# A change to a kernel

A Trainium2 kernel in raw Bass. Each change is traced through the code before it is run; then its result is given, and at the end why.

## The inputs

From the reference program:

~~~python
D_MODEL = 1024
BATCH = 1
SEQ = 256
DEPTH = 2
DEC_BATCH = 8
DEC_SEQ = 1
PAST_LEN = 2048
PAGE_SIZE = 128
N_EVEN = (DEPTH + 1) // 2
N_ODD = DEPTH // 2
MIX_A = D_MODEL // 2
MIX_B = D_MODEL - MIX_A
HG_HEAD_DIM = 128
HG_HEADS = MIX_A // HG_HEAD_DIM
GDN_HEAD_DIM = 128
GDN_HEADS = MIX_B // GDN_HEAD_DIM
GDN_CONV = 4
POOL_WINDOWS = (2, 4, 8, 16)
POOL_GROUPS = len(POOL_WINDOWS)
POOL_GROUP_DIM = D_MODEL // POOL_GROUPS
POOL_BUF = max(POOL_WINDOWS) - 1
D_FF = ((8 * D_MODEL // 3 + 127) // 128) * 128
IN_EVEN = 4 * MIX_A + 4 * MIX_B + 2 * GDN_HEADS
HG_CHUNK = 32
GDN_CHUNK = 64
EPS = 1e-6
kernel_name = 'hybrid_hgrn2_gdn_pool_decoder_step'
~~~

The reference program's inputs, by name, type and shape:

~~~text
x_prompt: float32 [1, 256, 1024]
x_sample: float32 [8, 1, 1024]
state_hgrn: float32 [1, 8, 4, 128, 128]
state_gdn: float32 [1, 8, 4, 128, 128]
state_gdn_conv: float32 [1, 8, 3, 1536]
state_pool: float32 [1, 8, 15, 1024]
hgrn_lb: float32 [1, 512]
w_in_even: float32 [1, 1024, 4104]
hgrn_norm_w: float32 [1, 128]
gdn_conv_w: float32 [1, 4, 1536]
gdn_a_log: float32 [1, 4]
gdn_dt_bias: float32 [1, 4]
gdn_norm_w: float32 [1, 128]
w_out_even: float32 [1, 1024, 1024]
pool_w_in: float32 [1, 1024, 1024]
pool_w_group: float32 [1, 4, 256, 256]
pool_scale: float32 [1, 1024]
norm_ffn1: float32 [2, 1024]
ffn1_w_gate: float32 [2, 1024, 2816]
ffn1_w_up: float32 [2, 1024, 2816]
ffn1_w_down: float32 [2, 2816, 1024]
norm_mix: float32 [2, 1024]
norm_ffn2: float32 [2, 1024]
ffn2_w_gate: float32 [2, 1024, 2816]
ffn2_w_up: float32 [2, 1024, 2816]
ffn2_w_down: float32 [2, 2816, 1024]
final_norm: float32 [1024]
~~~

## The kernel

This version passes the check below. Parts that the changes do not touch are left out, as marked.

~~~python
from contextlib import ExitStack
import numpy as np
import concourse.bass as bass
from concourse import mybir
F32 = mybir.dt.float32
F32R = mybir.dt.float32r
BF16 = mybir.dt.bfloat16
U16 = mybir.dt.uint16
ALU = mybir.AluOpType
ACT = mybir.ActivationFunctionType
P = 128
EPS = 1e-6
PROMPT, NSAMP = 256, 8
TOK = PROMPT + NSAMP
CH = PROMPT // P
D, DFF = 1024, 2816
KD, KF = D // P, DFF // P
# ... lines 18 to 34 left out
FFN_SLOTS = NB * 4 + KF
PROJ = [10, 11, 8, 9, 12, 13, 2, 3, 0, 1, 4, 5, 6, 7, 14, 15]
WO = [(0, 0), (1, 0), (0, 1), (1, 1), (2, 0), (2, 1), (3, 0), (3, 1)]
S_FFN = [0, FFN_SLOTS + 40, 2 * FFN_SLOTS + 40, 3 * FFN_SLOTS + 48]
S_PROJ = FFN_SLOTS
S_WOUT = S_PROJ + 32
# ... lines 41 to 43 left out
C_NORM, C_SCALE, C_CONV, C_HGN, C_GDN, NPAR = 0, 56, 64, 112, 113, 114
def build(nc, A, O_):
# ... lines 46 to 53 left out
    with ctx:
# ... lines 55 to 61 left out
        x = sb("x", [P, KD, TOK])
        hn = sb("hn", [P, KD, TOK])
        rstd = sb("rstd", [P, TOK])
# ... lines 65 to 70 left out
        par = sb("par", [P, NPAR])
        eps = sb("eps", [P, 1])
        WAB = sb("WAB", [P, KD, 8])
        SEL = sb("SEL", [P, 4, NSAMP])
        ab8 = sb("ab8", [8, 8])
        with ExitStack() as ffn_space:
            x_hi = sb("x_hi", [P, KD, TOK], F32R, ffn_space)
            x_lo = sb("x_lo", [P, KD, TOK], F32R, ffn_space)
# ... lines 79 to 82 left out
        XH = sb("XH", [P, KD * TOK])
        XL = sb("XL", [P, KD * TOK])
        HS1, HS2, TOTS = XL[:, 0:512], XL[:, 512:1024], XL[:, 1024:2048]
        PT = sb("PT", [P, 32, TOK])
        C = sb("C", [P, CT, TOK])
        O = sb("O", [P, KD, TOK])
        DEC = sb("DEC", [P, 8, P])
        AT = sb("AT", [P, 8, P])
        with ExitStack() as xw_space:
            xw_hi = sb("xw_hi", [P, KD, TOK], F32R, xw_space)
            xw_lo = sb("xw_lo", [P, KD, TOK], F32R, xw_space)
# ... lines 94 to 97 left out
        XVK = sb("XVK", [P, 24, P])
# ... lines 99 to 105 left out
        PTf = PT[:, :, :].rearrange("p a b -> p (a b)")
# ... lines 107 to 112 left out
        def SV(j):
# ... lines 114 to 116 left out
            if j in (4, 5):
                return XH[:, (j - 4) * 1024:(j - 3) * 1024].rearrange("p (b n) -> p b n", n=P)
# ... lines 119 to 124 left out
        KVH = sb("KVH", [P, 2, 32], F32R)
# ... lines 126 to 136 left out
        GB = XVK[0:8, :, :].rearrange("p i n -> p (i n)")[:, 0:8 * TOK].rearrange("p (a t) -> p a t", a=8)
        ROWS2 = O[:, :, :].rearrange("p a b -> p (a b)")
        PBUFR = SBUFS[:, :, :, :].rearrange("p a b n -> p (a b n)")
        ps = ctx.enter_context(nc.psum_tensor("ps", [P, 8, 512], F32))
        psA = ps[:, 4:6, :].rearrange("p b (i n) -> p (b i) n", n=P)
        psC = ps[:, 0:2, :].rearrange("p b (i n) -> p (b i) n", n=P)
        psD = ps[:, 2:4, :].rearrange("p b (i n) -> p (b i) n", n=P)
        psB = ps[:, 6:8, :].rearrange("p b (i n) -> p (b i) n", n=P)
        psAf, psCf = [ps[:, b:b + 2, :].rearrange("p b n -> p (b n)") for b in (4, 0)]
# ... lines 146 to 157 stand in the diff
        def st(name):
            if name not in stage_sem:
                stage_sem[name] = sem(name)
            return stage_sem[name]
        prow = X[:, 0, :]
        rows = [(n_ffn1[0], 0), (n_mix[0], 1), (n_ffn2[0], 2), (n_ffn1[1], 3), (n_mix[1], 4), (n_ffn2[1], 5),
                (n_fin, 6), (pool_scale[0], 7)]
        block = ctx.enter_context(nc.Block())
# ... lines 166 to 171 stand in the diff
            return base if i is None else base + i * per
        def samples_stored(eng, bufs=range(6)):
            for r in bufs:
                eng.wait_ge(st(f"samp_out{r}"), 32 if r < 2 else 16)
        def mixer_space_free(eng):
            eng.wait_ge(st("stored"), 16 * 3)
            eng.wait_ge(st("hs2_out"), 16)
            samples_stored(eng)
        def half_cols(flat, l, side):
            return flat.rearrange("p (j two r) -> p j two r", two=2, r=1 << l)[:, :, side, :]
        @block.sync
        def _(sp):
# ... lines 184 to 212 left out
            for src, r in rows[4:]:
                sp.dma_start(prow[8 * r:8 * r + 8, :], src.rearrange("(k p) -> k p", p=P)).then_inc(par_in, 16)
            ffn(0)
            for n, b in enumerate(PROJ):
                for half in range(2):
                    load4(S_PROJ + 2 * n + half, cols(w_in[0], half, b * BLK))
            for q, (n, half) in enumerate(WO):
                load4(S_WOUT + q, cols(w_out[0], half, n * BLK))
            ffn(1)
            ffn(2)
            for q in range(8):
                load4(S_PIN + q, cols(pool_in[0], q % 2, (3 - q // 2) * BLK))
            ffn(3)
            for c in range(3):
                sp.wait_ge(st(f"y_ok{c % 2}"), c // 2 + 1)
                if c < CH:
                    sp.dma_start(y_prompt[0, c * P:(c + 1) * P, :], PTf[:, c * D:(c + 1) * D]).then_inc(st("y_out"), 16)
# ... lines 230 to 257 stand in the diff
            act.wait_ge(st("gb_u"), 1)
            A.activation(GB[:, 6, :], GB[:, 7, :], ACT.Sigmoid).then_inc(st("beta"), 1)
            link(A.activation(GB[:, 1, :], GB[:, 0, :], ACT.Abs))
            link(A.activation(GB[:, 3, :], GB[:, 1, :], ACT.Exp, scale=-1.0))
            A.activation(ab8[:, 2:3], ab8[:, 1:2], ACT.Exp)
            A.activation(GB[:, 4, :], GB[:, 3, :], ACT.Ln, bias=1.0).then_inc(st("gb_ln"), 1)
            slots(6, 10)
            tap0(0)
            slots(10, 14)
# ... lines 267 to 271 left out
            A.activation(hn[:, :, :], C[:, 0:8, :], ACT.Square).then_inc(st("norm_sq"), 1)
            slots(15, 16)
            act.wait_ge(st("tok_T"), 1)
            A.copy(SMALL[:, 0:32], ps[:, 6, 0:32]).then_inc(st("gb_tok"), 1)
# ... lines 276 to 279 left out
            A.copy(SMALL[:, 128:160], ps[:, 7, 32:64]).then_inc(st("bs"), 1)
# ... lines 281 to 302 left out
            act.wait_ge(p_ready, 10)
            act.wait_ge(st("conv"), 2)
            act.wait_ge(st("crow_T"), 1)
            qa, fa = PT[:, 0:4, :], PT[:, 4:8, :]
# ... lines 307 to 314 left out
            A.copy(VT[:, :, :], psB).then_inc(st("vt"), 1)
            slots(27, 28)
            A.activation(qpv, qa[:, :, 0:PROMPT], ACT.Silu)
            A.activation(SMALL[:, 224:256].rearrange("p (h b) -> p h b", h=4), qa[:, :, PROMPT:TOK],
                         ACT.Silu).then_inc(st("hg_in"), 1)
            slots(28, 31)
            act.wait_ge(st("hvt_T"), 1)
            act.wait_ge(st("hg_in"), 1)
            A.copy(HVT, psD).then_inc(st("hvt"), 1)
            act.wait_ge(st("samp_vn"), 1)
# ... lines 325 to 331 stand in the diff
                act.wait_ge(st("inv_x"), l)
                if l == 1:
# ... lines 334 to 339 stand in the diff
                    A.copy(KVH[:, 0, :], SMALL[:, 192:224])
                    A.copy(KVH[:, 1, :].rearrange("p (h b) -> p h b", h=4), PT[:, 8:12, PROMPT:TOK])\
                        .then_inc(st("kv_hi"), 1)
                if l == LEVELS - 1:
                    gates[1]()
                    act.wait_ge(st("gates"), 1)
                    A.activation(PT[:, 12:16, :], PT[:, 12:16, :], ACT.Identity, scale=par[:, C_HGN:C_HGN + 1])
                    A.activation(PT[:, 28:32, :], PT[:, 28:32, :], ACT.Identity, scale=par[:, C_GDN:C_GDN + 1])\
# ... lines 348 to 350 left out
                if l < LEVELS - 1:
                    act.wait_ge(st("inv_u"), l)
                    A.copy(U[:, :, :], psC).then_inc(st("inv"), 1)
            act.wait_ge(st("hkt_T"), 1)
            A.copy(HKT, psC).then_inc(st("hkt"), 1)
            act.wait_ge(st("hs1_mm"), 1)
            A.copy(HS1, ps[:, 2, :]).then_inc(st("hs1"), 1)
            act.wait_ge(st("s1_mm"), 1)
            A.copy(S1[:, :, :], psA[:, 0:4, :]).then_inc(st("s1"), 1)
            act.wait_ge(st("ho_mm"), 1)
            samples_stored(act, (2, 3))
            A.copy(O[:, 0:4, 0:PROMPT], psC.rearrange("p (h c) t -> p h (c t)", h=4)).then_inc(st("o_a"), 1)
# ... lines 363 to 365 left out
            A.activation(hn[:, 0:4, :], O[:, 0:4, :], ACT.Square).then_inc(st("norm_sq"), 1)
# ... lines 367 to 370 left out
            A.copy(O[:, 4:8, 0:P], psA[:, 0:4, :])
            A.copy(O[:, 4:8, P:2 * P], psA[:, 4:8, :]).then_inc(st("o_b"), 1)
            act.wait_ge(st("o_b"), 1)
            A.activation(hn[:, 4:8, :], O[:, 4:8, :], ACT.Square).then_inc(st("norm_sq"), 1)
# ... lines 375 to 377 left out
            for k in range(KD):
                if k % 4 == 0:
                    act.wait_ge(st("o_norm"), 2 * (k // 4) + 2)
                A.copy(x_hi[:, k, :], O[:, k, :]).then_inc(st("o_hi"), 1)
            for q in range(8):
                tick(S_WOUT + q)
                if q in (3, 4):
                    norm(2, range(2 * q - 6, 2 * q - 4))
            norm(2, range(4, 8))
        def odd_scalar(act, tick, norm, root):
            tick(S_PIN)
            root(4)
# ... lines 390 to 394 left out
            nc.scalar.copy(C[0:23, 0:4, 0:256], ps[0:23, 0:2, :].rearrange("p b (i n) -> p (b i) n", n=256))\
                .then_inc(st("prow"), 1)
            norm(5)
        @block.scalar
        def _(act):
            chain = [0]
            def link(ins):
                chain[0] += 1
                ins.then_inc(act_chain, 1)
                act.wait_ge(act_chain, chain[0])
            def tick(s, i=None):
                w = s + LEAD
                if w >= TOTAL:
                    return
                if w >= SPL:
                    act.wait_ge(used, v(w - SPL + 1, i, 8))
                act.wait_ge(raw_in[w % RAW], v(16 * (w // RAW + 1), i, 16 * 8 // RAW))
                nc.scalar.copy(w_hi[:, w % SPL, :], raw[:, w % RAW, :]).then_inc(hi_done, 1)
# ... lines 413 to 438 stand in the diff
                    act.wait_ge(gate_done, v(b + 1, i, 2))
                    if b:
                        act.wait_ge(prod_done, v(b, i, 2))
                    nc.scalar.activation(sg[:, :, :], pr[:, :, :], ACT.Silu).then_inc(silu_done, 1)
                def round_a(b, i=None):
                    act.wait_ge(prod_done, v(b + 1, i, 2))
                    f = 2 * (b - b0) if i is None else i * 4 + 2 * (b - b0)
                    nc.scalar.copy(a_hi[:, bass.ds(f, 2), :], pr[:, :, :]).then_inc(ahi_done, 1)
                def blk(b, i=None):
# ... lines 448 to 451 left out
                    else:
                        root(FFN_NORM[n])
# ... lines 454 to 471 left out
                norm(FFN_NORM[n] + 1)
                tick(s1 + KF - 1)
            for src, r in rows[:4]:
                act.dma_start(prow[8 * r:8 * r + 8, :], src.rearrange("(k p) -> k p", p=P)).then_inc(par_in, 16)
            for s in range(-LEAD, 0):
                tick(s)
            act.wait_ge(x_T, 3)
            nc.scalar.copy(par[:, :], ps[:, 7, 0:NPAR]).then_inc(st("par_ok"), 1)
            act.wait_ge(st("par_ok"), 1)
# ... lines 481 to 487 stand in the diff
            odd_scalar(act, tick, norm, root)
            act.wait_ge(st("stored"), 16 * 5)
            ffn(3)
            root(6)
            act.wait_ge(rstd_done, 7)
            for c in (0, 2):
                n = P if c < CH else NSAMP
                act.wait_ge(st("y_T"), c + 1)
# ... lines 496 to 506 stand in the diff
                    back = CONV - 1 - j
                    for c in range(c0, c0 + 4):
                        w = C_CONV + j * CT + c
                        ins = V.scalar_tensor_tensor(C[:, c, back:PROMPT], PT[:, 16 + c, 0:PROMPT - back],
                                                     par[:, w:w + 1], C[:, c, back:PROMPT], ALU.mult, ALU.add)
                    if j:
                        link(ins)
                return ins
            def evac(n):
                dve.wait_ge(used, S_PROJ + 2 * n + 2)
# ... lines 517 to 530 stand in the diff
            link(conv(4, 1))
            slots(6, 8)
            dve.wait_ge(st("gb_ln"), 1)
            link(V.tensor_tensor(GB[:, 2, :], GB[:, 2, :], GB[:, 4, :], ALU.add))
# ... lines 535 to 541 stand in the diff
                return par[:, C_CONV + j * CT:C_CONV + (j + 1) * CT].unsqueeze(2).broadcast_to([P, CT, NSAMP])
            cs = C[:, :, PROMPT:TOK]
            hist = CB[:, :, :].rearrange("p c (b r) -> p c b r", r=CONV - 1)
            tmp = SMALL[:, 256:256 + CT * NSAMP].rearrange("p (c b) -> p c b", c=CT)
            link(V.tensor_tensor(cs, PT[:, 16:28, PROMPT:TOK], wall(CONV - 1), ALU.mult))
            for j in range(CONV - 1):
                link(V.tensor_tensor(tmp, hist[:, :, :, j], wall(j), ALU.mult))
                ins = V.tensor_tensor(cs, cs, tmp, ALU.add)
# ... lines 550 to 556 stand in the diff
            V.tensor_copy(CROW[0:11, :].rearrange("p (b n) -> p b n", n=512), ps[0:11, 4:7, :]).then_inc(st("crow"), 1)
            slots(14, 16)
            dve.wait_ge(st("gb_tok"), 1)
            tokv = SMALL[:, 0:32].rearrange("p (c y j) -> p c y j", c=2, y=2)
            beta = SMALL[:, 56:64]
            V.tensor_copy(beta.rearrange("p (c h) -> p c h", c=2), tokv[:, :, 1, 4:8])
            link(V.tensor_scalar(SMALL[:, 72:80].rearrange("p (c h) -> p c h", c=2), tokv[:, :, 1, 4:8], -1.0,
                                 None, ALU.mult))
            dve.wait_ge(st("cum_mm"), 1)
# ... lines 566 to 578 left out
            link(V.tensor_tensor(AT[:, :, :], DEC[:, :, :], strict[:, :].unsqueeze(1).broadcast_to([P, 8, P]),
                                 ALU.mult))
            link(V.tensor_tensor(DEC[:, :, :], DEC[:, :, :], upper[:, :].unsqueeze(1).broadcast_to([P, 8, P]),
# ... lines 582 to 606 left out
            def kv_parts(y, keys, values):
# ... lines 608 to 610 left out
                hi = KVH[:, :, :].bitcast(F32)
                k3, v3 = KV3[:, 0], KV3[:, 1]
                V.tensor_copy(k3[:, 0:2, :], hi[:, 0, :].unsqueeze(1).broadcast_to([P, 2, 32]))
                V.tensor_copy(v3[:, 0:3:2, :], hi[:, 1, :].unsqueeze(1).broadcast_to([P, 2, 32]))
                V.tensor_tensor(hb(k3[:, 2, :]), keys, hb(hi[:, 0, :]), ALU.subtract)
                V.tensor_tensor(hb(v3[:, 1, :]), values, hb(hi[:, 1, :]), ALU.subtract).then_inc(st("kv3"), 1)
            def kv_rows(y):
# ... lines 618 to 620 left out
                V.tensor_tensor(KM[:, :, :], ps[0:96, 7, 256:384].unsqueeze(1).broadcast_to([96, HEADS, P]),
                                headm[:, :].unsqueeze(2).broadcast_to([96, HEADS, P]), ALU.mult)
                V.tensor_tensor(VM[:, :, :], ps[0:96, 7, 384:512].unsqueeze(1).broadcast_to([96, NSAMP, P]),
                                diagm[:, :].unsqueeze(2).broadcast_to([96, NSAMP, P]), ALU.mult)\
                    .then_inc(st("kv_rows"), 1)
            idb = ident[:, :].unsqueeze(1).broadcast_to([P, 8, P])
            def mask(m):
                return lvl[:, m, :].bitcast(U16).unsqueeze(1).broadcast_to([P, 8, P])
# ... lines 629 to 649 left out
            link(V.tensor_tensor(hb(tmp2), C[:, 8:12, smp], rd[:, :, :, 1], ALU.subtract))
# ... lines 651 to 655 left out
            def level_update(l):
# ... lines 657 to 665 left out
                    lb, rb = left, right
                else:
                    tv = tots[-1].rearrange("p (j two) -> p j two", two=2)
                    left, right, nxt = tv[:, :, 0], tv[:, :, 1], TOTS[:, off:off + n]
                    q4 = QP.rearrange("p (j two r) -> p j two r", two=2, r=half)[:, :, 1, :]
                    k4 = KS.rearrange("p (j two r) -> p j two r", two=2, r=half)[:, :, 0, :]
                    lb = left.unsqueeze(2).broadcast_to([P, n, half])
                    rb = right.unsqueeze(2).broadcast_to([P, n, half])
                V.tensor_tensor(q4, q4, lb, ALU.mult)
# ... lines 675 to 681 stand in the diff
            def merge(tile, m, l, side, flat):
                return V.copy_predicated(
                    tile.rearrange("p i (j two r) -> p i j two r", two=2, r=1 << l)[:, :, :, side, :],
                    halves(m, l, side),
                    flat.rearrange("p (i j two r) -> p i j two r", i=8, two=2, r=1 << l)[:, :, :, side, :])
            def new_state(j):
                dve.wait_ge(st("samp_dec"), j + 1)
                dve.wait_ge(st("samp_outer"), j + 1)
                V.tensor_tensor(SV(j), SV(j), psD, ALU.add).then_inc(st("samp_new"), 1)
            kv_rows(0)
            for r in range(LEVELS + 1):
# ... lines 693 to 712 left out
                if r == 1:
                    kv_parts(1, hb(SMALL[:, 192:224]), PT[:, 8:12, smp])
# ... lines 715 to 717 left out
            V.tensor_tensor(KT[:, :, :], psA, SMALL[:, 80:88].unsqueeze(2).broadcast_to([P, 8, P]), ALU.mult)\
                .then_inc(st("kt"), 1)
            dve.wait_ge(st("vn0_mm"), 1)
            V.tensor_tensor(VN[:, 0:4, :], psB[:, 0:4, :], beta[:, 0:4].unsqueeze(2).broadcast_to([P, 4, P]), ALU.mult)\
# ... lines 722 to 726 left out
            link(V.tensor_tensor(hb(WV[:, 4, :]), hb(ps[:, 7, 160:192]), PT[:, 8:12, smp], ALU.mult))
            V.tensor_tensor(O[:, 4:8, smp], rd[:, :, :, 0], hb(WV[:, 2, :]), ALU.add).then_inc(st("so"), 1)
            V.tensor_tensor(O[:, 0:4, smp], hb(ps[:, 7, 0:32]), hb(WV[:, 4, :]), ALU.add).then_inc(st("so"), 1)
            totc = tots[-1].rearrange("p (h c) -> p h c", h=4)[:, :, 1:2].broadcast_to([P, 4, P])
# ... lines 731 to 738 left out
            link(V.tensor_tensor(VN[:, 4:8, :], psA[:, 4:8, :],
                                 SMALL[:, 52:56].unsqueeze(2).broadcast_to([P, 4, P]), ALU.mult))
            V.tensor_tensor(VT[:, 4:8, :], VT[:, 4:8, :], VN[:, 4:8, :], ALU.subtract).then_inc(st("rhs1"), 1)
            dve.wait_ge(st("vn1_mm"), 1)
            dve.wait_ge(st("rhs1"), 1)
            V.tensor_tensor(VN[:, 4:8, :], psB[:, 0:4, :], beta[:, 4:8].unsqueeze(2).broadcast_to([P, 4, P]), ALU.mult)\
                .then_inc(st("vn1"), 1)
            link(V.tensor_tensor(S2[:, :, :], S1[:, :, :], SMALL[:, 68:72].unsqueeze(2).broadcast_to([P, 4, P]),
                                 ALU.mult))
            def gated(y):
                o, gate = O[:, 4 * y:4 * y + 4, :], PT[:, 12 + 16 * y:16 + 16 * y, :]
# ... lines 750 to 759 left out
                for k in range(4 * y, 4 * y + 4):
                    dve.wait_ge(st("o_hi"), k + 1)
                    V.tensor_tensor(x_lo[:, k, :], O[:, k, :], x_hi[:, k, :].bitcast(F32), ALU.subtract)\
# ... lines 763 to 768 left out
            def out_ended(d):
                return used, S_WOUT + WO.index((d // 2, 1)) + 1
            for q in range(8):
                tick(S_WOUT + q)
                if q in (3, 4, 6):
                    residual(1.0, out_ended, None, {3: range(0, 2), 4: range(2, 4), 6: range(4, 6)}[q])
                if q in (4, 6):
                    for d in range(q - 4, q - 2):
                        weighted(2, d)
            residual(1.0, out_ended, None, range(6, 8))
            for d in range(4, 8):
                weighted(2, d)
        def odd_vector(dve, tick, link, residual, root_inverse):
            V = nc.vector
            W = PAD + TOK
            up = PTf[:, 0:KD * W].rearrange("p (k t) -> p k t", k=KD)
            wa = PTf[:, KD * W:2 * KD * W].rearrange("p (k t) -> p k t", k=KD)
            wb = PTf[:, 2 * KD * W:3 * KD * W].rearrange("p (k t) -> p k t", k=KD)
            dve.wait_ge(x_done, 8 * 5)
            tick(S_PIN)
            root_inverse(4)
# ... lines 790 to 794 left out
            for m, gi in enumerate(GROUPS):
                pair, w = slice(2 * gi, 2 * gi + 2), WINDOWS[gi]
                dve.wait_ge(used, S_PIN + 2 * m + 2)
# ... lines 798 to 803 left out
                for step in range(gi + 1):
                    back = 1 << step
                    lo = 2 * back - 1
                    link(V.tensor_tensor(dst[:, pair, lo:end], src[:, pair, lo:end], src[:, pair, lo - back:end - back],
# ... lines 808 to 811 left out
                out = hn[:, pair, :]
                V.scalar_tensor_tensor(out[:, :, 16:PROMPT], win[:, :, 16:], 1.0 / w, u[:, :, 16:], ALU.mult,
                                       ALU.subtract)
                us = up[:, pair, PAD + PROMPT:]
                hs = SMALL[:, 64 + 16 * gi:80 + 16 * gi].rearrange("p (k b) -> p k b", k=2)
                V.tensor_tensor(out[:, :, 0:16], win[:, :, 0:16],
                                cnt[:, gi, :].unsqueeze(1).broadcast_to([P, 2, 16]), ALU.mult)
                dve.wait_ge(st("hist_sums"), 1)
                link(V.tensor_tensor(hs, hs, us, ALU.add))
                V.tensor_tensor(out[:, :, 0:16], out[:, :, 0:16], u[:, :, 0:16], ALU.subtract)
                V.scalar_tensor_tensor(out[:, :, PROMPT:TOK], hs, 1.0 / w, us, ALU.mult, ALU.subtract)\
# ... lines 823 to 825 left out
            residual(par[:, C_SCALE:C_SCALE + 8], lambda d: (st("group_done"), GROUPS.index(d // 2) + 1), 5)
        @block.vector
        def _(dve):
            chain = [0]
            def link(ins):
                chain[0] += 1
                ins.then_inc(dve_chain, 1)
                dve.wait_ge(dve_chain, chain[0])
            def tick(s, i=None):
                w = s + LEAD
                if w >= TOTAL:
                    return
# ... lines 838 to 847 stand in the diff
                    dve.wait_ge(*ended(d))
                    sc = scale if isinstance(scale, float) else scale[:, d:d + 1]
                    nc.vector.scalar_tensor_tensor(x[:, d, :], ps[:, (z + 2) % 8 if n == 5 else d, 0:TOK], sc, x[:, d, :], ALU.mult, ALU.add)\
                        .then_inc(x_done, 1)
                    if n is not None and n < 6 and z > tiles[0]:
                        weighted(n, z - 1)
                if n is not None and n < 6:
                    weighted(n, tiles[-1])
# ... lines 856 to 881 stand in the diff
                    dve.wait_ge(used, v(s0 + 4 * (b - b0) + 2, i, 8))
                    if b > b0:
                        dve.wait_ge(alo_done, v(b, i, 2))
                    st4 = 4 * ((b - b0 + 1) % 2)
                    nc.vector.tensor_tensor(pr[:, :, :], ps[:, st4:st4 + 2, 0:TOK], rstd2, ALU.mult)\
                        .then_inc(gate_done, 1)
                def factor(b, i=None):
                    dve.wait_ge(silu_done, v(b + 1, i, 2))
                    nc.vector.tensor_tensor(sg[:, :, :], sg[:, :, :], rstd2, ALU.mult).then_inc(sg_done, 1)
                def prod(b, i=None):
                    dve.wait_ge(sg_done, v(b + 1, i, 2))
                    dve.wait_ge(used, v(s0 + 4 * (b - b0) + 4, i, 8))
# ... lines 894 to 896 left out
                def lo_a(b, i=None):
                    dve.wait_ge(ahi_done, v(b + 1, i, 2))
                    f = 2 * (b - b0) if i is None else i * 4 + 2 * (b - b0)
                    nc.vector.tensor_tensor(a_lo[:, bass.ds(f, 2), :], pr[:, :, :],
                                            a_hi[:, bass.ds(f, 2), :].bitcast(F32), ALU.subtract)\
                        .then_inc(alo_done, 1)
                def blk(b, i=None):
# ... lines 904 to 910 left out
                    else:
                        root_inverse(FFN_NORM[n])
# ... lines 913 to 926 left out
                dve.wait_ge(alo_done, b0 + NB)
# ... lines 928 to 932 left out
                residual(0.5, lambda d: (res_done, 8 * n + d + 1), FFN_NORM[n] + 1)
# ... lines 934 to 936 left out
            nc.vector.memset(ones[:, :], 1.0).then_inc(const_done, 1)
# ... lines 938 to 953 left out
                    ins = nc.vector.memset(cnt[:, gi, t:t + 1], 1.0 / (t + 1))
                link(ins)
            for d in range(KD):
                dve.wait_ge(x_T, 1 + d // 4)
                nc.vector.tensor_copy(x[:, d, :], ps[:, d, 0:TOK]).then_inc(x_done, 1)
            dve.wait_ge(st("par_ok"), 1)
            for s in range(-LEAD, 0):
                tick(s)
# ... lines 962 to 968 stand in the diff
            odd_vector(dve, tick, link, residual, root_inverse)
            dve.wait_ge(st("stored"), 16 * 5)
            ffn(3)
            dve.wait_ge(st("root_T"), 1)
            nc.vector.reciprocal(rinv[:, 0:2], ps[:, 1, 0:2])
            nc.vector.reciprocal(rinv[0:NSAMP, 2:3], ps[0:NSAMP, 1, 2:3]).then_inc(rstd_done, 1)
            dve.wait_ge(rstd_done, 7)
            dve.wait_ge(st("y_T"), 2)
            nc.vector.tensor_scalar(PTf[:, D:2 * D].rearrange("p (a b) -> p a b", a=2), ps[:, 4:6, :], rinv[:, 1:2],
# ... lines 978 to 995 stand in the diff
            pe.wait_ge(st("consts"), 2)
            pe.wait_ge(st("hist_in"), 16)
# ... lines 998 to 1006 stand in the diff
            pe.wait_ge(st("conv_hist"), 1)
            for c in range(CT):
                ins = tr(ps[0:11, 4 + c // 4, c % 4 * P:(c % 4 + 1) * P], PT[:, 16 + c, PROMPT - 3:TOK], ident[:, :])
            ins.then_inc(st("crow_T"), 1)
            slots(14, 16)
            pe.wait_ge(st("beta"), 1)
            pe.wait_ge(st("gb_g"), 1)
            pe.wait_ge(st("crow"), 1)
            for c in range(2):
                for y, row in ((0, 5), (1, 6)):
                    ins = tr(ps[:, 6, 16 * c + 8 * y:16 * c + 8 * y + 8], GB[:, row, c * P:(c + 1) * P], ident[0:8, 0:8])
            ins.then_inc(st("tok_T"), 1)
            for j in range(8):
                ins = mm(ps[:, 7, 8 * j:8 * j + 8], ident[0:8, j:j + 1].broadcast_to([8, P]),
                         GB[:, 5 if j < 4 else 6, PROMPT:TOK], start=True, stop=True)
# ... lines 1022 to 1027 left out
            for i, (c, h) in enumerate(ch):
                ins = mm(psA[:, i, :], gt[:, c, 0, h:h + 1].broadcast_to([P, P]), upper[:, :], start=True, stop=True)
# ... lines 1030 to 1033 left out
            for d in range(8):
                ins = mm(ps[0:8, 7, 0:TOK], esel[:, d, :], hn[:, d, :], start=d == 0, stop=d == 7)
# ... lines 1036 to 1041 left out
            for y, t0 in ((0, 4), (1, 0)):
                if y:
                    pe.wait_ge(st("qk_n"), 1)
                for h in range(4):
                    ins = mm(ps[:, 4 + h, 0:TOK], ident[0:8, t0 + h:t0 + h + 1].broadcast_to([8, P]), RN[:, 0:TOK],
# ... lines 1047 to 1092 left out
            pe.wait_ge(p_ready, 15)
            for i, (h, c) in enumerate(hc):
                ins = tr(psD[:, i, :], PT[:, 8 + h, c * P:(c + 1) * P], ident[:, :])
# ... lines 1096 to 1098 left out
            pe.wait_ge(p_ready, 16)
# ... lines 1100 to 1187 left out
            def mean_squares(y, bank):
                pe.wait_ge(st("norm_sq"), y + 2)
                for d in range(4):
                    ins = mm(ps[0:4, bank, 0:TOK], emean[:, d, 0:4], hn[:, 4 * y + d, :], start=d == 0, stop=d == 3)
                ins.then_inc(st("norm_ss"), 1)
            def factors(y, f):
                pe.wait_ge(st("norm_r"), y + 2)
                for h in range(4):
                    ins = mm(ps[:, 4 * y + h, 0:TOK], ident[0:4, h:h + 1].broadcast_to([4, P]), f, start=True,
# ... lines 1197 to 1214 left out
            for q, (n, half) in enumerate(WO):
# ... lines 1216 to 1221 left out
                for k4 in range(4):
                    k = 4 * half + k4
                    pe.wait_ge(st("o_lo"), k + 1)
                    for j in range(2):
                        ins = three(ps[:, 2 * n + j, 0:TOK], s, k4 * BLK + j * P, x_hi[:, k, :], x_lo[:, k, :],
                                    k == 0, k == KD - 1)
                ins.then_inc(used, 1)
            norm(2)
        def odd_tensor(pe, mm, three, first_slot, xw_slot, norm):
            tr = nc.tensor.transpose
            W = PAD + TOK
            up = PTf[:, 0:KD * W].rearrange("p (k t) -> p k t", k=KD)
# ... lines 1234 to 1236 left out
            for d in range(KD):
# ... lines 1238 to 1240 left out
            for q in range(1, 8):
                banks = (2 * (q // 2) + 2) % 8
                if banks == SSB and q % 2 == 0:
                    pe.wait_ge(root_done, 5)
                    pe.wait_ge(st("hist_sums"), 1)
                elif q % 2 == 0:
                    pe.wait_ge(x_done, 8 * 4 + banks + 2)
                xw_slot(S_PIN + q, q % 2, banks, 4 if q == 1 else None)
            pe.wait_ge(st("grp_in"), 32)
            for m, g in enumerate(GROUPS):
                if m == 3:
                    pe.wait_ge(st("pool_u"), 4)
                    for d in range(KD):
# ... lines 1254 to 1258 left out
                for j in range(2):
                    for kk in range(2):
                        w = group_w(g // 2)[:, 2 * (g % 2) + kk, j * P:(j + 1) * P]
                        ins = mm(ps[:, (2 * m + 2) % 8 + j, 0:TOK], w, hn[:, 2 * g + kk, :], start=kk == 0, stop=kk == 1)
                ins.then_inc(st("group_done"), 1)
            norm(5)
        @block.tensor
        def _(pe):
            mm = nc.tensor.matmul
            def three(out, s, c0, hi, lo, first, last):
                wh = w_hi[:, s % SPL, c0:c0 + P]
                wl = w_lo[:, s % SPL, c0:c0 + P]
                mm(out, wh, hi, start=first, stop=False)
                mm(out, wh, lo, start=False, stop=False)
                return mm(out, wl, hi, start=False, stop=last)
            def blk_slot(s, half, banks, i=None, k_wait=None, hi=x_hi, lo=x_lo, order=range(KD)):
                pe.wait_ge(lo_done, v(s + 1, i, 8))
                for k in order[4 * half:4 * half + 4]:
                    if k_wait:
                        pe.wait_ge(*k_wait(k))
                    for j in range(2):
                        ins = three(ps[:, banks + j, 0:TOK], s, k % 4 * BLK + j * P, hi[:, k, :], lo[:, k, :],
                                    k == order[0], k == order[-1])
                ins.then_inc(used, 1)
                return ins
# ... lines 1284 to 1290 stand in the diff
                    pe.wait_ge(sq_done, 8 * n + z + 1)
                    ins = mm(ps[:, sum_bank(n), 0:TOK], mean_w[:, :], hn[:, d, :], start=z == 0, stop=z == KD - 1)
                    if z == 0 and frees_slot:
                        ins.then_inc(used, 1)
                    if z == KD - 1:
                        ins.then_inc(ss_done, 1)
            def first_slot(s, banks, n):
                pe.wait_ge(x_done, 8 * n + (4 if n == 5 else banks + 2))
                xw_slot(s, 0, banks, n)
                norm(n, range(4, KD))
            def ffn(n):
                s0, b0, nn = S_FFN[n], NB * n, FFN_NORM[n]
                def blk(b, i=None):
                    s = s0 + 4 * (b - b0)
                    banks = 4 * ((b - b0 + 1) % 2)
                    for q in range(4):
# ... lines 1307 to 1312 left out
                        else:
                            if b == b0 and q == 2:
                                pe.wait_ge(x_done, 8 * nn + 8)
                            xw_slot(s + q, q % 2, banks + 2 * (q // 2),
                                    nn if b == b0 and (q == 1 or nn == 5) else None, i)
                blk(b0)
                pe.wait_ge(root_done, nn + 1)
# ... lines 1320 to 1323 left out
                def down(f, ds, i=None):
                    hi, lo = (a_hi[:, f, :], a_lo[:, f, :]) if i is None else \
                        [a[:, bass.ds(i * 8 + f, 1), :].rearrange("p a t -> p (a t)") for a in (a_hi, a_lo)]
                    for d in ds:
                        ins = three(ps[:, d, 0:TOK], s1 + f, d * P, hi, lo, f == 0, f == KF - 1)
                    return ins
                pe.wait_ge(lo_done, s1 + 2)
                pe.wait_ge(alo_done, b0 + NB - 1)
# ... lines 1332 to 1334 left out
                down(0, range(4, 8)).then_inc(used, 1)
                down(1, range(4, 8)).then_inc(used, 1)
                with pe.Fori(0, 2) as i:
                    for f in range(2, 10):
                        pe.wait_ge(lo_done, v(s1 + f + 1, i, 8))
                        down(f, range(8), i).then_inc(used, 1)
                for f in range(18, KF - 2):
                    pe.wait_ge(lo_done, s1 + f + 1)
                    down(f, range(8)).then_inc(used, 1)
                pe.wait_ge(lo_done, s1 + KF)
                pe.wait_ge(alo_done, b0 + NB)
                for d in range(KD):
                    ins = down(KF - 2, [d])
                    if d == KD - 1:
                        ins.then_inc(used, 1)
                    down(KF - 1, [d]).then_inc(res_done, 1)
                norm(nn + 1, frees_slot=True)
            pe.wait_ge(st("consts"), 1)
            pe.wait_ge(x_in, 48)
            for d in range(KD):
# ... lines 1355 to 1361 left out
            pe.wait_ge(par_in, 16 * 8)
            pe.wait_ge(st("conv_par_in"), 16 * 3)
            pe.wait_ge(x_done, 8)
            nc.tensor.transpose(ps[:, 7, 0:NPAR], prow[0:NPAR, :], ident[0:NPAR, 0:NPAR]).then_inc(x_T, 1)
            pe.wait_ge(const_done, 1)
            norm(0)
            ffn(0)
            even_tensor(pe, mm, three, blk_slot, first_slot, xw_slot, norm)
            ffn(1)
            ffn(2)
            odd_tensor(pe, mm, three, first_slot, xw_slot, norm)
            ffn(3)
            def back(c, half):
                n = P if c < CH else NSAMP
                for d in range(4 * half, 4 * half + 4):
                    ins = nc.tensor.transpose(ps[0:n, 2 + 2 * c + half, d % 4 * P:(d % 4 + 1) * P],
                                              XH[:, d * TOK + c * P:d * TOK + c * P + n], ident[:, :])
                return ins
            pe.wait_ge(xwhi_done, 8 * 6 + 4)
            pe.wait_ge(x_done, 8 * 6 + 7)
            for c in range(2):
                back(c, 0)
            norm(6, range(4, KD))
            back(2, 0)
            pe.wait_ge(xwhi_done, 8 * 7)
            pe.wait_ge(x_done, 8 * 7)
            back(0, 1).then_inc(st("y_T"), 1)
            pe.wait_ge(root_done, 7)
            for c in range(3):
                n = P if c < CH else NSAMP
                ins = mm(ps[0:n, 1, c:c + 1], rstd[0:1, c * P:c * P + n], ones[0:1, 0:1], start=True, stop=True)
# ... lines 1393 to 1396 left out
        def _(pool):
            G = nc.gpsimd
            n_chain = [0]
            def link(ins):
                n_chain[0] += 1
                ins.then_inc(pool_chain, 1)
                pool.wait_ge(pool_chain, n_chain[0])
# ... lines 1404 to 1411 left out
            pool.dma_start(ab8[0:4, 0:1], dt_bias.rearrange("a h -> h a")).then_inc(st("ab_in"), 16)
            pool.dma_start(ab8[0:4, 1:2], a_log.rearrange("a h -> h a")).then_inc(st("ab_in"), 16)
            pool.dma_start(WAB[:, :, :], w_in[0, :, 4096:4104].rearrange("(k p) n -> p k n", p=P))\
                .then_inc(st("ab_in"), 16)
# ... lines 1416 to 1423 left out
            for l in range(LEVELS):
# ... lines 1425 to 1427 left out
                for m, side, lo, hi in ((l, 1, 0, h - 1), (LEVELS + l, 0, h, 2 * h - 1)):
                    part = lvl[:, m, :].rearrange("p (j two r) -> p j two r", two=2, r=h)[:, :, side, :]
                    link(G.memset(part, 1.0))
                    link(G.affine_select(out=part, in_=part, compare_op=ALU.is_ge, fill=0.0, base=-lo,
                                         pattern=pat, channel_multiplier=1))
                    link(G.affine_select(out=part, in_=part, compare_op=ALU.is_ge, fill=0.0, base=hi,
# ... lines 1434 to 1450 left out
            pool.wait_ge(x_done, 8 * 2)
# ... lines 1452 to 1470 left out
            pool.wait_ge(used, S_PROJ + 32)
# ... lines 1472 to 1485 left out
            pool.wait_ge(x_done, 8 * 3)
# ... lines 1487 to 1508 left out
    arrays, ins, outs = {}, [], []
# ... lines 1510 to 1518 left out
~~~

## The check

Each version is built for the chip and then run in the instruction-level simulator with its race detector on. The run must end, and the outputs must be finite and agree with the reference within bounds. A version can fail by a data race, a semaphore race, a deadlock, NaN or inf, wrong values, a read of memory that it has not written, or a refusal by the build. The simulator fills memory that was never written with NaN and refuses most reads of bytes that still belong to an earlier tile.

## Change 1, to the kernel above

~~~diff
--- before.py
+++ after.py
@@ -146,12 +146,12 @@
         Xf = X.rearrange("p i n -> p (i n)")
         raw_in = [sem(f"raw_in{r}") for r in range(RAW)]
         (hi_done, lo_done, used, silu_done, prod_done, ahi_done, alo_done, res_done,
-         x_done, sq_done, ss_done, root_done, rstd_done, hn_done, xhi_done, xlo_done, xwhi_done, xwlo_done,
+         x_done, sq_done, ss_done, root_done, rstd_done, xwhi_done, xwlo_done,
          gate_done, sg_done, p_ready, const_done,
          par_in, x_in, x_T, dve_chain, act_chain, pool_chain) = [sem(n) for n in (
              "hi_done", "lo_done", "used", "silu_done", "prod_done", "ahi_done",
-             "alo_done", "res_done", "x_done", "sq_done", "ss_done", "root_done", "rstd_done", "hn_done", "xhi_done",
-             "xlo_done", "xwhi_done", "xwlo_done", "gate_done", "sg_done", "p_ready", "const_done", "par_in",
+             "alo_done", "res_done", "x_done", "sq_done", "ss_done", "root_done", "rstd_done",
+             "xwhi_done", "xwlo_done", "gate_done", "sg_done", "p_ready", "const_done", "par_in",
              "x_in", "x_T", "dve_chain",
              "act_chain", "pool_chain")]
         stage_sem = {}
@@ -166,6 +166,8 @@
         rstd2 = rstd[:, :].unsqueeze(1).broadcast_to([P, 2, TOK])
         def group_w(half):
             return (DEC, AT)[half][:, :, :].rearrange("p a b -> p (a b)").rearrange("p (a n) -> p a n", n=256)
+        def parts(n):
+            return (x_hi, x_lo) if n == 1 else (xw_hi, xw_lo)
         def sum_bank(n):
             return 2 if n == 5 else SSB
         def v(base, i, per):
@@ -230,28 +232,20 @@
                 else:
                     sp.dma_start(y_sample[:, 0, :], PTf[0:NSAMP, c * D:(c + 1) * D]).then_inc(st("y_out"), 16)
             sp.wait_ge(st("y_out"), 16 * 3)
-        def even_scalar(act, tick, link, norm, normed):
+        def even_scalar(act, tick, link, norm, root):
             A = nc.scalar
             def slots(lo, hi):
                 for q in range(lo, hi):
                     tick(S_PROJ + q)
-                    if q % 2 == 0 and q > 4:
-                        evac(q // 2 - 1)
-            def evac(n):
-                b = PROJ[n]
-                act.wait_ge(used, S_PROJ + 2 * n + 2)
-                if n == 2:
-                    act.wait_ge(p_ready, 2)
-                z = 2 * ((n + 1) % 2)
-                A.copy(PT[:, 2 * b:2 * b + 2, :], ps[:, z:z + 2, 0:TOK]).then_inc(p_ready, 1)
             def tap0(c0):
                 act.wait_ge(p_ready, c0 // 2 + 2 if c0 == 8 else (2 if c0 == 4 else 4))
                 for c in range(c0, c0 + 4):
                     w = C_CONV + (CONV - 1) * CT + c
                     ins = A.activation(C[:, c, 0:PROMPT], PT[:, 16 + c, 0:PROMPT], ACT.Identity, scale=par[:, w:w + 1])
                 ins.then_inc(st("tap0"), 1)
-            normed(1, S_PROJ)
-            slots(2, 6)
+            tick(S_PROJ)
+            root(1)
+            slots(1, 6)
             act.wait_ge(st("conv_hist_T"), 1)
             A.copy(CB[:, :, :], ps[:, 6, 0:CT * 24].rearrange("p (c r) -> p c r", c=CT)).then_inc(st("conv_hist"), 1)
             tap0(4)
@@ -325,7 +319,6 @@
             A.copy(KVH[:, 0, :].rearrange("p (h b) -> p h b", h=4), C[:, 4:8, PROMPT:TOK])
             A.copy(KVH[:, 1, :], WV[:, 0, :]).then_inc(st("kv_hi"), 1)
             slots(31, 32)
-            evac(15)
             gates = [lambda: A.activation(PT[:, 12:16, :], PT[:, 12:16, :], ACT.Sigmoid),
                      lambda: A.activation(PT[:, 28:32, :], PT[:, 28:32, :], ACT.Silu).then_inc(st("gates"), 1)]
             for l in range(1, LEVELS):
@@ -334,6 +327,7 @@
                     act.wait_ge(st("inv"), 1)
                 A.copy(half_cols(Xf, l, 0), half_cols(psAf, l, 0)).then_inc(st("inv_xc"), 1)
                 if l == 3:
+                    act.wait_ge(p_ready, 16)
                     gates[0]()
                 if l == 1:
                     act.wait_ge(st("kv3"), 1)
@@ -413,26 +407,16 @@
             def square(n, z, d):
                 act.wait_ge(x_done, 8 * n + z + 1)
                 nc.scalar.activation(hn[:, d, :], x[:, d, :], ACT.Square).then_inc(sq_done, 1)
-            def round_h(k):
-                act.wait_ge(hn_done, k + 1)
-                nc.scalar.copy(x_hi[:, k, :], hn[:, k, :]).then_inc(xhi_done, 1)
             def norm(n, tiles=range(KD)):
                 for z in tiles:
                     d = ORDER5[z] if n == 5 else z
                     square(n, z, d)
-                    out = xw_hi[:, d, :] if n < 6 else XH[:, d * TOK:(d + 1) * TOK]
+                    out = parts(n)[0][:, d, :] if n < 6 else XH[:, d * TOK:(d + 1) * TOK]
                     nc.scalar.activation(out, x[:, d, :], ACT.Identity,
                                          scale=par[:, 8 * n + d:8 * n + d + 1]).then_inc(xwhi_done, 1)
             def root(n):
                 act.wait_ge(ss_done, n + 1)
                 nc.scalar.activation(rstd[:, :], ps[:, sum_bank(n), 0:TOK], ACT.Sqrt, bias=eps[:, 0:1]).then_inc(root_done, 1)
-            def normed(n, s):
-                tick(s)
-                root(n)
-                for k in range(KD):
-                    round_h(k)
-                    if k == 3:
-                        tick(s + 1)
             def ffn(n):
                 s0, b0 = S_FFN[n], NB * n
                 def silu(b, i=None):
@@ -481,7 +465,7 @@
             act.wait_ge(const_done, 1)
             norm(0)
             ffn(0)
-            even_scalar(act, tick, link, norm, normed)
+            even_scalar(act, tick, link, norm, root)
             mixer_space_free(act)
             ffn(1)
             ffn(2)
@@ -496,11 +480,13 @@
                 nc.scalar.activation(PTf[0:n, c * D:(c + 1) * D].rearrange("p (a b) -> p a b", a=2),
                                      ps[0:n, 2 + 2 * c:4 + 2 * c, :], ACT.Identity, scale=rinv[0:n, c:c + 1])\
                     .then_inc(st(f"y_ok{c % 2}"), 1)
-        def even_vector(dve, tick, link, residual, weighted, normed):
+        def even_vector(dve, tick, link, residual, weighted, root_inverse):
             V = nc.vector
             def slots(lo, hi):
                 for q in range(lo, hi):
                     tick(S_PROJ + q)
+                    if q % 2 == 0 and q > 4:
+                        evac(q // 2 - 1)
             def conv(c0, n):
                 dve.wait_ge(st("tap0"), n)
                 for j in range(CONV - 2, -1, -1):
@@ -517,14 +503,19 @@
                 b, z = PROJ[n], 2 * ((n + 1) % 2)
                 V.tensor_tensor(PT[:, 2 * b:2 * b + 2, :], ps[:, z:z + 2, 0:TOK], rstd2, ALU.mult)\
                     .then_inc(p_ready, 1)
-            normed(1, S_PROJ, evac)
+            tick(S_PROJ)
+            root_inverse(1)
+            slots(1, 2)
+            evac(0)
+            dve.wait_ge(st("ab_in"), 48)
+            V.tensor_tensor(WAB[:, :, :], WAB[:, :, :], par[:, 8:16].unsqueeze(2).broadcast_to([P, KD, 8]), ALU.mult)\
+                .then_inc(st("wab"), 1)
             slots(2, 4)
             evac(1)
             slots(4, 6)
             dve.wait_ge(st("gb_mm"), 1)
-            dve.wait_ge(st("ab_in"), 48)
             dve.wait_ge(st("consts"), 2)
-            link(V.tensor_copy(GB[:, 7, :], ps[0:8, 7, 0:TOK]))
+            link(V.tensor_tensor(GB[:, 7, :], ps[0:8, 7, 0:TOK], rstd[0:8, :], ALU.mult))
             V.tensor_scalar(GB[:, 0, :], GB[:, 7, :], ab8[:, 0:1], None, ALU.add).then_inc(st("gb_u"), 1)
             dve.wait_ge(st("gb_u"), 1)
             link(V.tensor_scalar(GB[:, 2, :], GB[:, 0, :], 0.0, None, ALU.max))
@@ -535,7 +526,7 @@
             V.tensor_scalar(GB[:, 5, :], GB[:, 2, :], ab8[:, 2:3], -1.0, ALU.mult, ALU.mult).then_inc(st("gb_g"), 1)
             slots(8, 10)
             link(conv(0, 2))
-            slots(10, 12)
+            slots(10, 13)
             dve.wait_ge(st("conv_hist"), 1)
             dve.wait_ge(p_ready, 6)
             def wall(j):
@@ -550,7 +541,7 @@
                 if j < CONV - 2:
                     link(ins)
             ins.then_inc(st("conv"), 1)
-            slots(12, 14)
+            slots(13, 14)
             dve.wait_ge(st("conv"), 1)
             conv(8, 3).then_inc(st("conv"), 1)
             dve.wait_ge(st("crow_T"), 1)
@@ -675,7 +666,7 @@
                 V.tensor_tensor(k4, k4, rb, ALU.mult)
                 V.tensor_tensor(nxt, left, right, ALU.mult).then_inc(st("hg_lvl"), 1)
                 tots.append(TOTS[:, off:off + n])
-            dve.wait_ge(used, S_PROJ + 32)
+            evac(15)
             def halves(m, l, side):
                 return half_cols(lvl[:, m, :].bitcast(U16), l, side).unsqueeze(1)\
                     .broadcast_to([P, 8, P >> (l + 1), 1 << l])
@@ -838,10 +829,6 @@
                 dve.wait_ge(hi_done, v(w + 1, i, 8))
                 nc.vector.tensor_tensor(w_lo[:, w % SPL, :], raw[:, w % RAW, :],
                                         w_hi[:, w % SPL, :].bitcast(F32), ALU.subtract).then_inc(lo_done, 1)
-            def lo_h(k):
-                dve.wait_ge(xhi_done, k + 1)
-                nc.vector.tensor_tensor(x_lo[:, k, :], hn[:, k, :], x_hi[:, k, :].bitcast(F32), ALU.subtract)\
-                    .then_inc(xlo_done, 1)
             def residual(scale, ended, n=None, tiles=range(KD)):
                 for z in tiles:
                     d = ORDER5[z] if n == 5 else z
@@ -856,26 +843,14 @@
             def weighted(n, z):
                 dve.wait_ge(xwhi_done, 8 * n + z + 1)
                 d = ORDER5[z] if n == 5 else z
-                nc.vector.scalar_tensor_tensor(xw_lo[:, d, :], x[:, d, :], par[:, 8 * n + d:8 * n + d + 1],
-                                               xw_hi[:, d, :].bitcast(F32), ALU.mult, ALU.subtract)\
+                hi, lo = parts(n)
+                nc.vector.scalar_tensor_tensor(lo[:, d, :], x[:, d, :], par[:, 8 * n + d:8 * n + d + 1],
+                                               hi[:, d, :].bitcast(F32), ALU.mult, ALU.subtract)\
                     .then_inc(xwlo_done, 1)
             def root_inverse(n):
                 dve.wait_ge(root_done, n + 1)
                 nc.vector.reciprocal(rstd[:, :], rstd[:, :]).then_inc(rstd_done, 1)
                 dve.wait_ge(rstd_done, n + 1)
-            def normed(n, s, evac):
-                tick(s)
-                root_inverse(n)
-                for k in range(KD):
-                    nc.vector.scalar_tensor_tensor(hn[:, k, :], x[:, k, :], par[:, 8 * n + k:8 * n + k + 1],
-                                                   rstd[:, :], ALU.mult, ALU.mult).then_inc(hn_done, 1)
-                    if k:
-                        lo_h(k - 1)
-                    if k == 2:
-                        evac(0)
-                    if k == 4:
-                        tick(s + 1)
-                lo_h(KD - 1)
             def ffn(n):
                 s0, b0 = S_FFN[n], NB * n
                 def gate(b, i=None):
@@ -962,7 +937,7 @@
             for d in range(KD):
                 weighted(0, d)
             ffn(0)
-            even_vector(dve, tick, link, residual, weighted, normed)
+            even_vector(dve, tick, link, residual, weighted, root_inverse)
             mixer_space_free(dve)
             ffn(1)
             ffn(2)
@@ -978,18 +953,17 @@
                                     None, ALU.mult).then_inc(st("y_ok1"), 1)
         def even_tensor(pe, mm, three, blk_slot, first_slot, xw_slot, norm):
             tr = nc.tensor.transpose
-            nwait = (lambda k: (xlo_done, k + 1))
             first_slot(S_PROJ, 2, 1)
             xw_slot(S_PROJ + 1, 1, 2, 1)
             pe.wait_ge(root_done, 2)
             for q in range(2):
-                xw_slot(S_PROJ + 2 + q, q, 0)
+                blk_slot(S_PROJ + 2 + q, q, 0)
             def slots(lo, hi):
                 for q in range(lo, hi):
                     n = q // 2
                     if n >= 2 and q % 2 == 0:
                         pe.wait_ge(p_ready, n - 1)
-                    blk_slot(S_PROJ + q, q % 2, 2 * ((n + 1) % 2), None, nwait if n == 2 else None)
+                    blk_slot(S_PROJ + q, q % 2, 2 * ((n + 1) % 2))
             ch = [(c, h) for c in range(2) for h in range(4)]
             hc = [(h, c) for h in range(4) for c in range(2)]
             slots(4, 6)
@@ -998,9 +972,9 @@
             for c in range(CT):
                 ins = tr(ps[:, 6, c * 24:(c + 1) * 24], ROWS2[0:24, c * P:(c + 1) * P], ident[0:24, 0:24])
             ins.then_inc(st("conv_hist_T"), 1)
-            pe.wait_ge(st("ab_in"), 48)
+            pe.wait_ge(st("wab"), 1)
             for k in range(KD):
-                ins = mm(ps[0:8, 7, 0:TOK], WAB[:, k, :], hn[:, k, :], start=k == 0, stop=k == KD - 1)
+                ins = mm(ps[0:8, 7, 0:TOK], WAB[:, k, :], x[:, k, :], start=k == 0, stop=k == KD - 1)
             ins.then_inc(st("gb_mm"), 1)
             slots(6, 14)
             pe.wait_ge(p_ready, 6)
@@ -1284,7 +1258,7 @@
             def xw_slot(s, half, banks, n=None, i=None):
                 order = ORDER5 if n == 5 else range(KD)
                 blk_slot(s, half, banks, i, n is not None and (lambda k: (xwlo_done, 8 * n + order.index(k) + 1)),
-                         xw_hi, xw_lo, order)
+                         *parts(n), order)
             def norm(n, tiles=range(4), frees_slot=False):
                 for z in tiles:
                     d = ORDER5[z] if n == 5 else z
~~~

### Trace

1. Hunks in order.
 - Semaphores: `hn_done, xhi_done, xlo_done` removed.
 - `parts(n)` added: x_hi/x_lo for n==1, else xw_hi/xw_lo.
 - even_scalar: its `evac`, the `normed` call and `evac(15)` go; `tick(S_PROJ)`, `root(1)`, `slots(1, 6)` come; `wait_ge(p_ready, 16)` is added at l==3.
 - Scalar `round_h` and `normed` removed; `norm` writes `parts(n)[0]`.
 - even_vector: `evac` moves into its `slots`; WAB is scaled in place; GB row 7 is multiplied by rstd; slots split 10–13 and 13–14; `evac(15)` replaces a wait on `used`.
 - Vector `lo_h` and `normed` removed; `weighted` uses `parts(n)`.
 - even_tensor: slots 2 and 3 use `blk_slot`; slots 4 and 5 lose their k_wait; the gate matmul reads `x` and waits on `wab`; `xw_slot` passes `*parts(n)`.

2. Do names and semaphores still match? The tuple has 8+7+4+6 = 25 names and the string list has 25 in the same order. No printed line still uses the three removed names. The unpack holds.

3. Arithmetic: does everything that consumed normalised hn now get rstd? The projection inputs become x·w with w = `par[:, 8:16]`, and every block 0..15 goes through the vector `evac`, which multiplies by `rstd2`. The gate rows need the weight and rstd separately: WAB is `[P, KD, 8]` times `par[:, 8:16]` broadcast over the last axis, so entry (p,k) gets the weight of channel k·128+p, and GB row 7 multiplies by `rstd[0:8, :]`. rstd is applied elsewhere on all partitions per token, so rows 0..7 hold the factor. The values match the old formula.

4. Legality of the new operands. `tensor_tensor(GB[:, 7, :], ps[0:8, 7, ...], rstd[0:8, :])` has one PSUM input, within the one-PSUM-input limit that the Trainium skill's PSUM page gives for VectorE. The WAB multiply has two SBUF inputs, both starting at partition 0. The gate matmul has fp32 WAB and fp32 x, as it had fp32 hn. x_hi is F32R like xw_hi.

5. Are x_hi and x_lo free while ffn(0) ends? ffn(0) calls `xw_slot` with n = 0 or None, so it reads xw_hi/xw_lo. `norm(1)` on ACT and `weighted(1, z)` on DVE write x_hi/x_lo. These stand in ffn_space beside the FFN buffers, not over them. XH and XL take their place afterwards: XH has the size of x_hi and XL that of x_lo, so PT begins past both. Projection slots already read x_hi through slot 31 before the change, so the later users of XH/XL (SV(4), SV(5), HS1, HS2 and TOTS among them) had to stay clear until `used` reached S_PROJ+32.

6. Does PE wait for the new writes? Slot 0 waits per k for `xwlo_done` 9..12, slot 1 for 13..16. Each `weighted` waited `xwhi_done`, and each ACT write waited `x_done`. Slots 2 onward follow in PE order with no k_wait, after 16 was seen, so x_hi, x_lo and x are all complete. The dropped `nwait` is covered. x in the gate matmul is rewritten only by `residual` after S_WOUT slots have ended.

7. WAB: the DMA is the third of three on `ab_in`, so 48 is the total, each a full 16. DVE waits 48, scales, increments `wab`; PE waits `wab` 1. par was waited for via `par_ok`. ab8 is still covered on DVE, and ACT reads it after `gb_u`.

8. Does the early evacuation run? Blocks alternate z = 2, 0. PE slot 4 (banks 2,3) waits p_ready 1; DVE does `evac(0)` after tick 1, before waiting on `ab_in`. `evac(1)` comes after tick 3, waiting used S_PROJ+4, which needs no p_ready. At q=6 `evac(2)` waits S_PROJ+6, whose slot 4 needs p_ready 1. At q=8 `evac(3)` waits S_PROJ+8, whose slot 6 needs p_ready 2. At q=10 `evac(4)` needs slot 8, p_ready 3; at q=12 `evac(5)` needs slot 10, p_ready 4. Each need is met by an earlier DVE evac.

9. The crossed waits of that stretch. DVE waits `gb_mm` with p_ready 2; PE needs slots 4 and 5 and `wab`, both available. `conv(4, 1)` needs ACT's `tap0(4)`, p_ready 2: met. `gb_ln` comes from ACT before its slots 6. `conv(0, 2)` needs tap0(0), p_ready 4: `evac(3)` in slots(8,10) precedes it. Would `wait_ge(p_ready, 6)` hang on its own engine? Under slots(10, 12) it would, as evac(5) falls at q=12; the split to 13 puts `evac(5)` before the wait. Then slots(14,16) does `evac(6)` at S_PROJ+14, which PE reaches after slot 13, p_ready 5.

10. Later blocks: the calls of `slots(16..32)` on DVE and PE lie in left-out lines, so their interleaving with evac(7)..evac(14) cannot be read. The printed ends can. ACT waits p_ready 10 for PT 0..7, which blocks 6..9 write. PE waits p_ready 15 for psD and 16 before psC. `evac(15)` on DVE stands where DVE already waited for S_PROJ+32, before the level loop. Formerly ACT's evac(15) came after its waits for `samp_vn`, so PE's work past p_ready 16 was not needed for `samp_vn`. No cycle shows.

11. Gates: does ACT read PT after the right blocks? PT 12..15 are blocks 12, 13 and PT 28..31 are blocks 14, 15. The new `wait_ge(p_ready, 16)` at l==3 precedes `gates[0]` and, in ACT order, `gates[1]`. The l==1 copy of PT 8..11 waits `kv3`, which DVE raises after its blocks 10, 11 in FIFO order.

12. rstd lifetime: it is rewritten by `root(2)`. That waits `ss_done`, behind squares that wait `x_done` from residuals issued on DVE after evac(15). ACT also saw p_ready 16. The last read is over. rstd's own reciprocal is covered by `wait_ge(rstd_done, n + 1)` before evac(0).

13. PSUM: evac(n) reads banks PE rewrites only at block n+2, after p_ready n+1. Slots 2 and 3 on banks 0,1 keep the wait on `root_done`. hn is next written by ACT's Square over C, after ss_done 2 was seen and PE no longer reads hn for the gates.

14. Weighing: no fault is found in the printed lines. The riskiest new access is the projection reading x_hi/x_lo written during the end of ffn(0), closed by the `xwlo_done` waits in `xw_slot(..., 1)`. The residual risk is a hang in the unprinted slot interleaving, now that DVE evacuates. The forecast is a pass.

Verdict before the run: it passes the check (chance of passing: 80 in 100).

### Result

The version passed the check. It also gave the right result on a Trainium2 chip.

## Why change 1 passed

A near version deadlocked:

~~~text
DeadlockException: Deadlock detected!
simulate(): machine quiescent with 21 timeline(s) still parked — deadlock:
  core 0 I-1180: parked on SemWait { wait: SyncWait { sync_type: semaphore, id: 121, ant_name: Some("p_ready"), wait_mode: sem_ge_imm, wait_value: Some(6), wait_reg: None }, receive_overhead_ns: 8 }
  core 0 I-2532: parked on SemWait { wait: SyncWait { sync_type: semaphore, id: 121, ant_name: Some("p_ready"), wait_mode: sem_ge_imm, wait_value: Some(6), wait_reg: None }, receive_overhead_ns: 7 }
[cut]
~~~

From that version to this one:

~~~diff
--- before.py
+++ after.py
@@ -527,5 +527,5 @@
             slots(8, 10)
             link(conv(0, 2))
-            slots(10, 12)
+            slots(10, 13)
             dve.wait_ge(st("conv_hist"), 1)
             dve.wait_ge(p_ready, 6)
@@ -542,5 +542,5 @@
                     link(ins)
             ins.then_inc(st("conv"), 1)
-            slots(12, 14)
+            slots(13, 14)
             dve.wait_ge(st("conv"), 1)
             conv(8, 3).then_inc(st("conv"), 1)
~~~

The risky spot is the DVE queue. The change moves evacuation of blocks 2 to 15 from ACT to DVE: block 15 by its own call `evac(15)`, blocks 2 to 14 in the vector `slots`, where `evac(q // 2 - 1)` runs only at even q above 4. Every `p_ready` increment now comes from DVE itself, while DVE also has `dve.wait_ge(p_ready, 6)`. The sixth increment is `evac(5)`, issued at q = 12. `slots(10, 13)` includes q = 12, so `evac(5)` precedes the wait. It needs PE slots 10 and 11, and slot 10 waits only for `p_ready` 4, which `evac(3)` gives.

The near version has `slots(10, 12)`: q reaches 11, the last evacuation is `evac(4)`, and `p_ready` stays at 5. DVE then waits for an increment queued behind its own wait. The message shows I-1180 and I-2532 parked on `p_ready` at 6. It names no engines; one is likely DVE. The other is likely PE at `pe.wait_ge(p_ready, 6)` or ACT in `tap0(8)`. In the old kernel ACT made that increment, so the same split was harmless there.

The deciding rule comes from the code: an engine that alone raises a count must issue the increment before its own wait. The message confirms the value 6.

The trace in hindsight. The forecast was right. Step 9 decided it: it placed `evac(5)` at q = 12, ahead of `wait_ge(p_ready, 6)`, and said `slots(10, 12)` would hang, as the near version did. Recounts agree: 25 semaphore names on each side, `xwlo_done` 9 to 16, slot 12 waiting for `p_ready` 5. Step 10 rested partly on left-out lines, namely the interleaving of `evac(7)` to `evac(14)` and what follows PE's wait for 16. Step 5 leaned on left-out allocations and on left-out users of XH and XL. The pass settles these doubts for the simulator, and the chip run gave the right result.

To carry over. When increments of a counting semaphore move to an engine that also waits on it, count that engine's increments issued before each of its waits. Check the exact loop trip that issues the needed one.
